# A change to a kernel

A Trainium2 kernel in raw Bass. Each change is traced through the code before it is run; then its result is given, and at the end why.

## The inputs

From the reference program:

~~~python
D_MODEL = 2048
BATCH = 1
SEQ = 256
DEPTH = 1
CHUNK = 64
HEAD_DIM = 128
SWA_Q_HEADS = 8
SWA_KV_HEADS = 2
WINDOW = 128
WINDOW_CHUNKS = WINDOW // CHUNK
SB_HEADS = 8
SB_BLOCK = 128
DN_HEADS = 8
DN_CONV = 4
SWA_Q_W = SWA_Q_HEADS * HEAD_DIM
SWA_KV_W = SWA_KV_HEADS * HEAD_DIM
SB_W = SB_HEADS * HEAD_DIM
DN_W = DN_HEADS * HEAD_DIM
IN_WIDTHS = (SWA_Q_W, SWA_KV_W, SWA_KV_W,
             SB_W, SB_W, SB_W,
             3 * DN_W, DN_HEADS, DN_HEADS, DN_W,
             D_MODEL, D_MODEL, D_MODEL)
N_IN = sum(IN_WIDTHS)
N_GROUPS = 4
EXPERTS_PER_GROUP = 8
N_EXPERTS = N_GROUPS * EXPERTS_PER_GROUP
TOP_K = 2
D_EXPERT = 512
MOE_BLOCK = 128
PLE_DIM = 256
kernel_name = "hybrid_swa_stickbreak_gdn_hiermoe"
~~~

The reference program's inputs, by name, type and shape:

~~~text
x: float32 [1, 256, 2048]
p: float32 [1, 1, 256, 256]
mix_norm: float32 [1, 2048]
w_in: float32 [1, 2048, 14864]
swa_q_norm: float32 [1, 128]
swa_k_norm: float32 [1, 128]
swa_sinks: float32 [1, 8]
sb_q_norm: float32 [1, 128]
sb_k_norm: float32 [1, 128]
dn_conv: float32 [1, 4, 3072]
dn_a_log: float32 [1, 8]
dn_dt_bias: float32 [1, 8]
dn_out_norm: float32 [1, 128]
w_branch_a: float32 [1, 1024, 2048]
w_branch_b: float32 [1, 1024, 2048]
w_branch_c: float32 [1, 1024, 2048]
w_out: float32 [1, 2048, 2048]
ffn_norm: float32 [1, 2048]
w_group: float32 [1, 2048, 4]
b_group: float32 [1, 4]
w_router: float32 [1, 2048, 32]
b_router: float32 [1, 32]
w_e_gate: float32 [1, 32, 2048, 512]
w_e_up: float32 [1, 32, 2048, 512]
w_e_down: float32 [1, 32, 512, 2048]
ple_norm: float32 [1, 2048]
w_ple_gate: float32 [1, 2048, 2048]
w_ple_proj: float32 [1, 256, 2048]
~~~

## The kernel

This version passes the check below. Parts that the changes do not touch are left out, as marked.

~~~python
import concourse.bass as bass
from concourse import mybir
from contextlib import ExitStack
F32 = mybir.dt.float32
I32 = mybir.dt.int32
ALU = mybir.AluOpType
ACT = mybir.ActivationFunctionType
AX = mybir.AxisListType
ds = bass.ds
P = 128
D = 2048
KT = D // P
S = 256
TT = S // P
CH = 64
NCH = S // CH
NH = 8
SWQ, SWK, SWV = 0, 1024, 1280
SBQ, SBK, SBV = 1536, 2560, 3584
DNQ, DNK, DNV, DNAB, DNZ = 4608, 5632, 6656, 7680, 7696
GATE = 8720
N_IN = GATE + 3 * D
NE, NG, EPG = 32, 4, 8
DE = 512
WIN = 32
NSLOT = 2 * S
PLE = 256
HS = P ** -0.5
EPS = 1e-6
BIG = 1e30
F_NGC, F_BETA, F_BEG, F_KD, F_SINK, F_EGL, F_CONV = 0, 2, 4, 6, 8, 9, 13
NF = 25
EXP_LN_SET = 6
PRO = (1, 1, 1, 1, 0, 0, 0, 0)
def hybrid_trunk(nc, x, p, mix_norm, w_in, swa_q_norm, swa_k_norm, swa_sinks, sb_q_norm, sb_k_norm, dn_conv,
# ... lines 36 to 38 left out
    with ctx:
        def sb(name, shape, dt=F32):
            return ctx.enter_context(nc.sbuf_tensor(name, shape, dt))
        sems = {}
        base = {name: (group, i) for group, names in (
            ("pool_step", ("iota", "ident", "consts")),
            ("pe_step", ("rows_bc", "abT", "ab_tok", "ksw_ss", "gc", "logits", "counts", "slots", "pT_mm")),
            ("act_step", ("x_rms", "abT_sb", "ksw_sq", "ksw_rt", "vt_sw", "ab_sp", "gc_exp", "egl", "x1_rms", "gexps",
                          "x3_rms")),
            ("dve_step", ("eps", "rb", "kT_sw", "ab_v", "g", "gc_sb", "maxes", "chosen", "windows", "jobs", "sel", "pT",
                          "x2_all"))) for i, name in enumerate(names)}
        base.update(h_tok=("x_n", 2), x3n=("x_n", 4), hT=("xnT", 8), hT_in=("xnT_in", 8), x3T=("xnT", 16),
                    x3T_in=("xnT_in", 16))
        for b in range(3):
            base[f"gfull{b}"] = (f"full{b}", 16 * (NH + PRO[b]))
            base[f"gused{b}"] = (f"used{b}", NH + PRO[b])
            base[f"bfull{b}"] = (f"full{3 + b}", 16 * (NH + PRO[3 + b]))
            base[f"bused{b}"] = (f"used{3 + b}", NH + PRO[3 + b])
            base[f"plfull{b}"] = (f"mfull{b}", 16 * NE)
        for b in range(2):
            base[f"wofull{b}"] = (f"full{6 + b}", 16 * NH)
        def sem(name):
            name = base.get(name, (name, 0))[0]
            if name not in sems:
                sems[name] = ctx.enter_context(nc.semaphore(name))
            return sems[name]
        def event(name, n):
            name, before = base.get(name, (name, 0))
            return sem(name), n + before
        ring = sb("ring", [P, 24576])
        x_tok = sb("x_tok", [P, TT, D])
        xnT = sb("xnT", [P, KT, S])
        mo = sb("mo", [P, 10240])
        hp = sb("hp", [P, 4096])
        merged = mo[:, 0:4096].rearrange("p (f s) -> p f s", f=KT)
        outs = mo[:, 4096:10240].rearrange("p (b h s) -> p b h s", b=3, h=NH)
        xs = mo[:, 0:KT * (NSLOT + WIN)].rearrange("p (t s) -> p t s", t=KT)
        Gb = hp[:, 0:2048].rearrange("p (h s) -> p h s", h=NH)
        nBb = hp[:, 2048:4096].rearrange("p (h s) -> p h s", h=NH)
        slot = [ring[:, 2048 * s:2048 * s + 2048].rearrange("p (t n) -> p t n", t=KT) for s in range(8)]
        arenas = [[ring, 16384, 24576], [mo, 0, 4096]]
        def tmp(n):
            for a in arenas:
                if a[1] + n <= a[2]:
                    a[1] += n
                    return a[0][:, a[1] - n:a[1]]
            raise MemoryError(n)
        cv, ex = tmp(768), tmp(768)
        sq_sb, r_sb, qk_sb, sq_dn, r_dn, qk_dn, vt_sw, pttt = (tmp(512) for _ in range(8))
        za, sp, am, smx, pT = (tmp(384) for _ in range(5))
# ... lines 89 to 100 left out
        head = sb("head", [P, NF, NH])
# ... lines 102 to 112 left out
        iota = sb("iota", [P, NSLOT + WIN])
        ioi = xnT[:, :, :].rearrange("p t s -> p (t s)")[:, 0:NSLOT + WIN].bitcast(I32)
        wr = sb("wr", [P, KT, NG + NE])
        lg = sb("lg", [P, TT, NG + NE])
# ... lines 117 to 124 left out
        pw = sb("pw", [P, 4])
        tail = mo[:, KT * (NSLOT + WIN):10240]
        sel = tail[:, 0:1024].rearrange("p (t s) -> p t s", t=TT)
        xw = tail[:, 0:512].rearrange("p (t s) -> p t s", t=KT)
        sw = tail[:, 512:768].rearrange("p (t s) -> p t s", t=TT)
        swT = tail[:, 768:1024].rearrange("p (t s) -> p t s", t=TT)
        hh, hT, eg = tail[:, 1024:1152], tail[:, 1152:1280], tail[:, 1280:1408]
        ysb = raw_dn[:, :, :].rearrange("p a b -> p (a b)")[:, 0:512]
        pple = xnT[:, :, :].rearrange("p t s -> p (t s)").rearrange("p (t n) -> p t n", t=TT)
        h_tok = hp[:, :].rearrange("p (t k c) -> p t k c", t=TT, k=KT)
        x_n = hp[:, :].rearrange("p (t n) -> p t n", t=TT)
        x3T = hp[:, :].rearrange("p (t s) -> p t s", t=KT)
        x3n = mo[:, 0:4096].rearrange("p (t n) -> p t n", t=TT)
        dump = mo[:, 4096:6144]
        br_slot = [hp[:, 1024 * b:1024 * b + 1024].rearrange("p (t n) -> p t n", t=8) for b in range(3)]
        wo_slot = [ring[:, 8192 * (b + 1):8192 * (b + 2)].rearrange("p (t n) -> p t n", t=KT) for b in range(2)]
        m_flat = [ring[:, 4096 * i:4096 * i + 4096].rearrange("p (a n) -> p a n", a=1) for i in range(6)]
        m_gu = [ring[:, 4096 * i:4096 * i + 4096].rearrange("p (t n) -> p t n", t=8) for i in range(4)]
        m_down = [ring[:, 4096 * i:4096 * i + 4096].rearrange("p (a t n) -> p a t n", a=1, t=2) for i in (4, 5)]
        pl_slot = [ring[:, 8192 * i:8192 * i + 8192].rearrange("p (t n) -> p t n", t=KT) for i in range(3)]
        esig = [ring[:, 6144 + 256 * b:6400 + 256 * b] for b in range(3)]
        macc = ring[:, 6912:7168]
        pe_e = [mo[:, 8192 + 512 * i:8704 + 512 * i] for i in range(2)]
        wpp = hp[:, :].rearrange("p (t n) -> p t n", t=2)
        pin = raw_sb
        bank = [ctx.enter_context(nc.psum_tensor(f"bank{i}", [P, 512], F32)) for i in range(8)]
        ab_psum = bank[6][:, 64:96].rearrange("p (t n) -> p t n", t=TT)
        w_in_v = w_in.rearrange("a (t p) n -> p (a t) n", p=P)
        w_br_v = [w.rearrange("a (t p) n -> p (a t) n", p=P) for w in (w_branch_a, w_branch_b, w_branch_c)]
        w_out_v = w_out.rearrange("a (t p) n -> p (a t) n", p=P)
        weg_v = w_e_gate.rearrange("a e (p t) n -> p (a e) (t n)", p=P)
        weu_v = w_e_up.rearrange("a e (p t) n -> p (a e) (t n)", p=P)
        wed_v = w_e_down.rearrange("a e (t p) n -> p (a e) t n", p=P)
        wpg_v = w_ple_gate.rearrange("a (t p) n -> p (a t) n", p=P)
        wpp_v = w_ple_proj.rearrange("a (t p) n -> p (a t) n", p=P)
        out_v = out.rearrange("a (t p) n -> p (a t) n", p=P)
        def tile_cols(s, h):
            return (SBQ, SBK, DNQ, DNK, DNV, SBV, DNZ, SWQ)[s] + h * P
# ... lines 163 to 165 left out
        def _(sp):
            sp.dma_start(x_tok[:], x.rearrange("a (t p) n -> p (a t) n", p=P)).then_inc(sem("x_in"), 16)
            small = [(ng[:], mix_norm.rearrange("a (t p) -> p (a t)", p=P)),
                     (abw[:], w_in_v[:, :, DNAB:DNAB + 16]),
# ... lines 170 to 184 left out
            for s, c in enumerate((SWK, SWK + P, SWV, SWV + P)):
                sp.dma_start(slot[s], w_in_v[:, :, c:c + P]).then_inc(sem(f"full{s}"), 16)
            for s in range(8):
                if PRO[s]:
                    sp.wait_ge(*event(f"used{s}", 1))
                sp.dma_start(slot[s], w_in_v[:, :, ds(tile_cols(s, 0), P)]).then_inc(sem(f"full{s}"), 16)
            with sp.Fori(1, NH) as h:
                for s in range(8):
                    sp.wait_ge(*event(f"used{s}", h + PRO[s]))
                    sp.dma_start(slot[s], w_in_v[:, :, ds(tile_cols(s, 1) + (h - 1) * P, P)]).then_inc(sem(f"full{s}"), 16)
            for b in range(3):
                sp.wait_ge(*event(f"used{b}", NH + PRO[b]))
                sp.dma_start(slot[b], w_in_v[:, :, GATE + b * D:GATE + b * D + P]).then_inc(sem(f"gfull{b}"), 16)
            sp.wait_ge(*event("decays_used", NH))
            for b in range(3):
                sp.dma_start(br_slot[b], w_br_v[b][:, :, 0:P]).then_inc(sem(f"bfull{b}"), 16)
            for s in range(4, 8):
                sp.wait_ge(*event(f"used{s}", NH))
            sp.dma_start(wo_slot[0], w_out_v[:, :, 0:512]).then_inc(sem("wofull0"), 16)
            with sp.Fori(1, KT) as f:
                for b in range(3):
                    sp.wait_ge(*event(f"gused{b}", f))
                    sp.dma_start(slot[b], w_in_v[:, :, ds(GATE + b * D + f * P, P)]).then_inc(sem(f"gfull{b}"), 16)
                    sp.wait_ge(*event(f"bused{b}", f))
                    sp.dma_start(br_slot[b], w_br_v[b][:, :, ds(P + (f - 1) * P, P)]).then_inc(sem(f"bfull{b}"), 16)
            sp.wait_ge(*event("head", NH + 1))
            sp.dma_start(wo_slot[1], w_out_v[:, :, 512:1024]).then_inc(sem("wofull1"), 16)
            for b in range(3):
                sp.wait_ge(*event(f"gused{b}", KT))
            def expert_piece(i, e):
                if i < 2:
                    return sp.dma_start(m_flat[i], weg_v[:, ds(e, 1), i * 4096:i * 4096 + 4096])
                if i < 4:
                    return sp.dma_start(m_flat[i], weu_v[:, ds(e, 1), (i - 2) * 4096:(i - 2) * 4096 + 4096])
                return sp.dma_start(m_down[i - 4], wed_v[:, ds(e, 1), 2 * (i - 4):2 * (i - 4) + 2, :])
            sp.wait_ge(*event("merged", KT))
            expert_piece(0, 0).then_inc(sem("mfull0"), 16)
            expert_piece(1, 0).then_inc(sem("mfull1"), 16)
            for n in range(2, 4):
                sp.wait_ge(*event("wo_mm", 2 * (n - 1)))
                sp.dma_start(wo_slot[n - 2], w_out_v[:, :, n * 512:n * 512 + 512]).then_inc(sem(f"wofull{n - 2}"), 16)
            for i in range(2, 6):
                sp.wait_ge(*event("wo_mm", 6 + 2 * ((i - 2) // 2)))
                expert_piece(i, 0).then_inc(sem(f"mfull{i}"), 16)
            sp.wait_ge(*event("gathered", KT))
            for j in range(TT):
                sp.dma_start(pin[:, j, :], p.rearrange("l a (t p) n -> p (l a t) n", p=P)[:, j, :]).then_inc(sem("p_in"), 16)
            sp.dma_start(wpp[:], wpp_v).then_inc(sem("p_in"), 16)
            with sp.Fori(1, NE) as e:
                for i in range(6):
                    sp.wait_ge(*event(f"mused{i}", e))
                    expert_piece(i, e).then_inc(sem(f"mfull{i}"), 16)
            for n in range(4):
                s = n % 3
                if n < 3:
                    sp.wait_ge(*event(f"mused{2 * s}", NE))
                    sp.wait_ge(*event(f"mused{2 * s + 1}", NE))
                else:
                    sp.wait_ge(*event("gple_done", 2))
                sp.dma_start(pl_slot[s], wpg_v[:, :, n * 512:n * 512 + 512]).then_inc(sem(f"plfull{s}"), 16)
            for n in range(4):
                for t in range(TT):
                    sp.wait_ge(*event("result", 2 * n + t + 1))
                    sp.dma_start(out_v[:, t, n * 512:n * 512 + 512], x_tok[:, t, n * 512:n * 512 + 512])\
                      .then_inc(sem("stored"), 16)
            sp.wait_ge(*event("stored", 16 * 4 * TT))
        @block.gpsimd
        def _(pool):
            sel_ = pool.affine_select
            pool.iota(ioi, pattern=[[1, NSLOT + WIN]], base=0, channel_multiplier=0)
            pool.memset(ident[:], 0.0)
            pool.memset(ones[:], 1.0)
            pool.memset(nones[:], -1.0)
            pool.memset(capsb[:], 0.0)
            pool.memset(capdn[:], 0.0)
            pool.memset(masksw[:], 0.0)
            pool.drain()
            pool.tensor_copy(iota[:], ioi).then_inc(sem("iota"), 1)
            sel_(out=ident[:], in_=ident[:], compare_op=ALU.not_equal, fill=1.0, base=0, pattern=[[-1, P]],
                 channel_multiplier=1).then_inc(sem("ident"), 1)
            sel_(out=negL[:], in_=nones[:], compare_op=ALU.is_ge, fill=0.0, base=0, pattern=[[-1, P]], channel_multiplier=1)
            sel_(out=upper[:], in_=ones[:], compare_op=ALU.is_gt, fill=0.0, base=0, pattern=[[1, P]], channel_multiplier=-1)
            for b in (0, 2):
                sel_(out=capsb[:, b, :], in_=capsb[:, b, :], compare_op=ALU.is_gt, fill=-BIG, base=0,
                     pattern=[[1, P]], channel_multiplier=-1)
            sel_(out=capdn[:], in_=capdn[:], compare_op=ALU.is_ge, fill=-BIG, base=0, pattern=[[1, P]], channel_multiplier=-1)
            sel_(out=nmask[:], in_=nones[:], compare_op=ALU.is_gt, fill=0.0, base=0, pattern=[[1, P]], channel_multiplier=-1)
            sel_(out=cumc[:], in_=ones[:], compare_op=ALU.is_ge, fill=0.0, base=0, pattern=[[1, P]], channel_multiplier=-1)
            sel_(out=sufc[:], in_=ones[:], compare_op=ALU.is_gt, fill=0.0, base=0, pattern=[[-1, P]], channel_multiplier=1)
            pool.drain()
            pool.memset(capdn[0:CH, CH:P], -BIG)
            pool.memset(nmask[0:CH, CH:P], 0.0)
            pool.memset(cumc[0:CH, CH:P], 0.0)
            pool.drain()
            pool.memset(sufc[CH:P, 0:CH], 0.0)
            pool.memset(masksw[CH:P, 1, CH:P], -BIG)
            pool.drain()
            pool.memset(masksw[0:CH, 0, CH:P], -BIG)
            pool.memset(masksw[0:CH, 2, CH:P], -BIG)
            pool.drain()
            pool.memset(masksw[:, 1, 0:CH], -BIG)
            pool.tensor_scalar(desc[:, 0:NG], iota[:, 0:NG], -1.0, float(NG), ALU.mult, ALU.add)
            pool.tensor_scalar(desc[:, NG:NG + NE], iota[:, 0:NE], -1.0, float(NE), ALU.mult, ALU.add)
            pool.tensor_scalar(thr[:], iota[0:NE, 0:8], float(WIN), float(WIN), ALU.mult, ALU.add)
            pool.drain().then_inc(sem("consts"), 1)
        @block.tensor
        def _(pe):
            mm = pe.matmul
            pe.wait_ge(*event("small_in", 16 * 20))
            pe.wait_ge(*event("consts", 1))
            mm(bank[6][:, 0:60], ones[0:1, :], rows[0:1, 0:60], start=True, stop=True).then_inc(sem("rows_bc"), 1)
            pe.wait_ge(*event("ident", 1))
            def transposes(src, ready, evac, base):
                for i in range(8):
                    t, k = i // 4, 4 * (i % 4)
                    if i % 4 == 0:
                        pe.wait_ge(*event(ready, base // 4 + t + 1))
                    if i >= 4:
                        pe.wait_ge(*event(evac, base + i - 3))
                    for j in range(4):
                        m = pe.transpose(bank[2 + i % 4][:, j * P:j * P + P], src(t, k + j), ident[:])
                    m.then_inc(sem(evac + "_in"), 1)
            transposes(lambda t, k: x_n[:, t, k * P:k * P + P], "x_n", "xnT", 0)
            pe.wait_ge(*event("xnT", 8))
            for k in range(KT):
                m = mm(bank[7][0:16, 0:S], abw[:, k, :], xnT[:, k, :], start=(k == 0), stop=(k == KT - 1))
            m.then_inc(sem("abT"), 1)
            def tile_T(b, c0, w, part=0, n=KT):
                for k in range(part, part + n):
                    m = mm(b[:, c0:c0 + S], w[:, k, :], xnT[:, k, :], start=(k == 0), stop=(k == KT - 1))
                return m
            def tile_tok(b, c0, w, part=0, n=2 * KT):
                for i in range(part, part + n):
                    t, k = i // KT, i % KT
                    m = mm(b[:, c0 + t * P:c0 + t * P + P], xnT[:, k, t * P:t * P + P], w[:, k, :],
                           start=(k == 0), stop=(k == KT - 1))
                return m
            for g in range(2):
                pe.wait_ge(*event(f"full{g}", 16))
                tile_T(bank[0], g * S, slot[g]).then_inc(sem(f"used{g}"), 1)
            pe.wait_ge(*event("abT_sb", 1))
            pe.wait_ge(*event("rb", 1))
# ... lines 327 to 329 left out
            for g in range(2):
                pe.wait_ge(*event(f"full{2 + g}", 16))
                tile_tok(bank[1], g * S, slot[2 + g]).then_inc(sem(f"used{2 + g}"), 1)
            pe.wait_ge(*event("ksw_sq", 1))
            mm(bank[2][:], ones[:], sq_sb, start=True, stop=True).then_inc(sem("ksw_ss"), 1)
# ... lines 335 to 343 left out
            TILE_TOK = (5,)
            def dense(h, q):
                s, part = q // 4, q % 4
                b = bank[s % 2]
                if part == 0:
                    pe.wait_ge(*event(f"full{s}", (h + 1 + PRO[s]) * 16))
                    if s >= 2:
                        pe.wait_ge(*event(f"raw{s - 2}", h + 1))
# ... lines 352 to 357 left out
                if part == 3:
                    m.then_inc(sem(f"used{s}"), 1)
            def mix(m, n, dense):
                for q in range(4):
# ... lines 362 to 446 left out
                for c in range(NCH):
# ... lines 448 to 452 left out
                    if c:
                        pe.wait_ge(*event("dn_state", 3 * n - 3 + c))
                        m_ = mm(bank[6][r, t * P:t * P + P], nwT[:, cc], state, start=False, stop=True)
                    m_.then_inc(sem("dn_v"), 1)
                    if c:
                        mm(bank[4][:, cc], state, eG[:, cc], start=True, stop=False)
                    dense(22 + 2 * c)
                    pe.wait_ge(*event("dn_vn", 4 * n - 3 + c))
# ... lines 461 to 467 left out
                    dense(23 + 2 * c)
                dense(30)
                dense(31)
                pe.wait_ge(*event("dn_osq", n))
                mm(bank[2][:, 0:S], ones[:], sq_dn[:, 0:S], start=True, stop=True).then_inc(sem("dn_oss"), 1)
            pe.wait_ge(*event("kT_sw", 1))
            pe.wait_ge(*event("vt_sw", 1))
            for q in range(32):
                dense(0, q)
            with pe.Fori(1, NH) as h:
                mix(h - 1, h, lambda q: dense(h, q))
            mix(NH - 1, NH, lambda q: None)
            pe.wait_ge(*event("head", NH + 1))
            def gates(f, first):
                for b in range(3):
                    pe.wait_ge(*event(f"gfull{b}", (f + 1) * 16))
                    if not first:
                        pe.wait_ge(*event("merged", f))
                    for k in range(KT):
                        m = mm(bank[b][:, 0:S], slot[b][:, k, :], xnT[:, k, :], start=(k == 0), stop=(k == KT - 1))
                    m.then_inc(sem(f"gused{b}"), 1)
                    pe.wait_ge(*event(f"bfull{b}", (f + 1) * 16))
                    for k in range(8):
                        m = mm(bank[3 + b][:, 0:S], br_slot[b][:, k, :], outs[:, b, k, :], start=(k == 0), stop=(k == 7))
                    m.then_inc(sem(f"bused{b}"), 1)
            gates(0, True)
            with pe.Fori(1, KT) as f:
                gates(f, False)
            pe.wait_ge(*event("merged", KT))
            for n in range(4):
                for t in range(TT):
                    i = 2 * n + t
                    if t == 0:
                        pe.wait_ge(*event(f"wofull{n % 2}", 16 * (n // 2 + 1)))
                    if i >= 2:
                        pe.wait_ge(*event("x1", i - 1))
                    for k in range(KT):
                        m = mm(bank[6 + t][:], merged[:, k, t * P:t * P + P], wo_slot[n % 2][:, k, :],
                               start=(k == 0), stop=(k == KT - 1))
                    m.then_inc(sem("wo_mm"), 1)
            transposes(lambda t, k: h_tok[:, t, k, :], "h_tok", "hT", 0)
            pe.wait_ge(*event("hT", 8))
            for t in range(TT):
                for k in range(KT):
                    m = mm(bank[6][:, t * 36:t * 36 + 36], xnT[:, k, t * P:t * P + P], wr[:, k, :],
                           start=(k == 0), stop=(k == KT - 1))
            m.then_inc(sem("logits"), 1)
            pe.wait_ge(*event("chosen", 1))
            O = rt[:, 6]
            mm(bank[7][:, 0:32], upper[:], O[:, 0, :], start=True, stop=False, skip_group_check=True)
            mm(bank[7][:, 32:64], upper[:], O[:, 1, :], start=False, stop=False, skip_group_check=True)
            mm(bank[7][:, 32:64], ones[:], O[:, 0, :], start=False, stop=False, skip_group_check=True)
            mm(bank[6][0:NE, 128:256], O[:, 0, :], ones[:], start=True, stop=False)
            mm(bank[6][0:NE, 128:256], O[:, 1, :], ones[:], start=False, stop=True).then_inc(sem("counts"), 1)
            pe.wait_ge(*event("windows", 1))
            for t in range(TT):
                mm(bank[7][:, t * 32:t * 32 + 32], cntb, upper[0:NE, 0:NE], start=False, stop=(t == 1),
                   skip_group_check=True)
            mm(bank[2][:, 0:32], cntb, upper[0:NE, 0:NE], start=True, stop=True)
# ... lines 527 to 535 left out
            def combine(v, t):
                if t == 0:
                    pe.wait_ge(*event("y", v))
                pe.wait_ge(*event("x2", 2 * v - 1 + t))
                for j in range(4):
                    m = mm(bank[4 + j][:], swT[32 * j:32 * j + 32, t, :], ysb[32 * j:32 * j + 32, :], start=True, stop=True)
                return m
# ... lines 543 to 580 left out
            def expert(e, e1):
                more = pe.value_load(jobs[0:1, 0, ds(e, 1)], min_val=0, max_val=7)
                w0 = pe.value_load(jobs[0:1, 1, ds(e, 1)], min_val=0, max_val=64)
                with pe.If(more > 0):
                    with pe.Fori(0, more) as w:
                        window(w0 + w + 1, e1 * 16, False)
                window(w0 + more + 1, e1 * 16, True)
# ... lines 588 to 607 left out
            for t in range(TT):
                combine(w0 + more + 2, t).then_inc(sem("c_mm"), 1)
            transposes(lambda t, k: x3n[:, t, k * P:k * P + P], "x3n", "x3T", 0)
            pe.wait_ge(*event("x3T", 8))
# ... lines 612 to 621 left out
        def bc(ap, shape):
            return ap.to_broadcast(shape)
        @block.scalar
        def _(act):
            def f(out, in_, func, **kw):
                return act.activation(out, in_, func, **kw)
            def load_exp_ln():
                act.add_instruction(mybir.InstLoadActFuncSet(act_func_set_id=EXP_LN_SET, name=nc.get_next_instruction_name(),
                                                             engine=mybir.EngineType.Activation))
            def inverse_root(to, of, scale):
                f(to, of, ACT.Ln, scale=scale, bias=epsb[:, 0:1])
                act.drain()
                return f(to, to, ACT.Exp, scale=-0.5)
            load_exp_ln()
            def mean_squares(ready):
                for t in range(TT):
                    f(dump, x_tok[:, t, :], ACT.Square, accum_out=rs2[:, t:t + 1])
                    act.drain()
                inverse_root(rs2[:, 4:6], rs2[:, 0:2], 1.0 / D).then_inc(sem(ready), 1)
            act.wait_ge(*event("x_in", 16))
            act.wait_ge(*event("eps", 1))
            mean_squares("x_rms")
            act.wait_ge(*event("abT", 1))
            f(abT[0:16, :], bank[7][0:16, 0:S], ACT.Copy).then_inc(sem("abT_sb"), 1)
            act.wait_ge(*event("used1", 1))
            f(sq_sb, bank[0][:], ACT.Square).then_inc(sem("ksw_sq"), 1)
            act.wait_ge(*event("ksw_ss", 1))
            inverse_root(r_sb, bank[2][:], 1.0 / P).then_inc(sem("ksw_rt"), 1)
            act.wait_ge(*event("used3", 1))
            f(vt_sw, bank[1][:].rearrange("p (g n) -> p g n", g=2), ACT.Copy).then_inc(sem("vt_sw"), 1)
            act.wait_ge(*event("ab_v", 1))
            f(gt[:, 1, :], gt[:, 0, :], ACT.Abs)
# ... lines 654 to 663 left out
            for i in range(0, 8, 2):
                act.wait_ge(*event("diag_mm", i + 1))
                t, hq = i // 4, (i // 2) % 2
                f(Gb[:, 4 * hq:4 * hq + 4, t * P:t * P + P], bank[4][:].rearrange("p (h n) -> p h n", h=4), ACT.Copy)
                act.drain().then_inc(sem("Gb"), 1)
            f(head[:, F_EGL:F_EGL + 4, :], Gb.rearrange("p h (c s) -> p c h s", c=NCH)[:, :, :, CH - 1], ACT.Exp)\
                .then_inc(sem("egl"), 1)
            def evacuate(s, h):
                to = (raw_sb[:, 0, :], raw_sb[:, 1, :], raw_dn[:, 0, 3:], raw_dn[:, 1, 3:], raw_dn[:, 2, 3:], None,
                      raw_z, raw_sw)[s]
                act.wait_ge(*event(f"used{s}", h + 1 + PRO[s]))
                if s == 5:
                    i = f(v_sb, bank[s % 2][:, 0:S].rearrange("p (t n) -> p t n", t=TT), ACT.Copy)
                else:
                    i = f(to, bank[s % 2][:, 0:S], ACT.Copy)
                i.then_inc(sem(f"raw{s}"), 1)
            def mix(n, evac):
                act.drain()
                act.wait_ge(*event("head", n))
                f(sq_sb, raw_sb[:, :, :].rearrange("p a s -> p (a s)"), ACT.Square).then_inc(sem("sb_sq"), 1)
                f(sq_sw, raw_sw, ACT.Square)
# ... lines 685 to 723 left out
                act.wait_ge(*event("dn_p", n))
                f(pm, bank[7][:, 0:S], ACT.Copy).then_inc(sem("dn_roundp"), 1)
                act.wait_ge(*event("sw_prT", n))
                f(pT, bank[4][:, 0:384], ACT.Copy).then_inc(sem("sw_pT"), 1)
                for r in range(5):
                    act.wait_ge(*event("dn_sqr", 6 * n - 5 + r))
                    f(pm, bank[7][:, 0:S], ACT.Copy).then_inc(sem("dn_roundp"), 1)
                    if r == 0:
                        evac(3)
                        act.wait_ge(*event("sw_av", n))
                        f(outs[:, 0, ds(n - 1, 1), :].rearrange("p a s -> p (a s)"), bank[5][:, 0:S], ACT.Copy)\
                            .then_inc(sem("sw_out"), 1)
                    if r == 4:
                        evac(4)
                    if r == 2:
                        act.wait_ge(*event("sb_av", n))
                        f(outs[:, 1, ds(n - 1, 1), :].rearrange("p a s -> p (a s)"), bank[5][:, S:2 * S], ACT.Copy)\
                            .then_inc(sem("sb_out"), 1)
                act.wait_ge(*event("dn_w", n))
                f(nwT, bank[7][:, 0:S], ACT.Copy, scale=-1.0).then_inc(sem("dn_nw"), 1)
                evac(5)
                act.wait_ge(*event("dn_sz", n))
                evac(6)
                act.wait_ge(*event("dn_ds", 4 * n))
                f(sq_dn[:, 0:S], bank[4][:, 0:S], ACT.Square).then_inc(sem("dn_osq"), 1)
                evac(7)
                act.wait_ge(*event("dn_oss", n))
                inverse_root(r_dn[:, 0:S], bank[2][:, 0:S], 1.0 / P).then_inc(sem("dn_ort"), 1)
            for s in range(8):
                evacuate(s, 0)
            with act.Fori(1, NH) as h:
                mix(h, lambda s: evacuate(s, h))
            mix(NH, lambda s: None)
            def gates(f1):
                for b in range(3):
                    act.wait_ge(*event(f"gused{b}", f1))
                    f(esig[b], bank[b][:, 0:S], ACT.Sigmoid).then_inc(sem(f"gsig{b}"), 1)
            gates(1)
            with act.Fori(2, KT + 1) as f1:
                act.wait_ge(*event("merged", f1 - 1))
                gates(f1)
            load_exp_ln()
            act.wait_ge(*event("x1", 8))
            mean_squares("x1_rms")
            act.wait_ge(*event("maxes", 1))
            f(rsm[:, 8, :], rsm[:, 7, :], ACT.Exp)
            for t in range(TT):
                f(lg[:, t, 0:NG], lg[:, t, 0:NG], ACT.Exp, bias=rsm[:, 6, t:t + 1], accum_out=rsm[:, 9, t:t + 1])
            act.drain().then_inc(sem("gexps"), 1)
            for k in range(1, KT, 2):
                act.wait_ge(*event("gather_mm", k + 1))
                act.wait_ge(*event("gathered", k))
                f(xs[:, k, 0:NSLOT], bank[2 + k % 4][:], ACT.Copy, scale=ngf[:, k:k + 1]).then_inc(sem("gathered"), 1)
            def window(v):
                act.wait_ge(*event("gate_mm", v))
                f(eg, bank[0][:, 0:P], ACT.Sigmoid).then_inc(sem("gate_sig"), 1)
                act.wait_ge(*event("swT_mm", v))
                f(swT, bank[2][:, 0:S].rearrange("p (t n) -> p t n", t=TT), ACT.Copy).then_inc(sem("swT"), 1)
                act.wait_ge(*event("hT_mm", v))
                f(hT, bank[2][:, S:S + P], ACT.Copy).then_inc(sem("hidT"), 1)
                act.wait_ge(*event("y_mm", v))
                f(ysb, bank[3][:], ACT.Copy).then_inc(sem("y"), 1)
            act.wait_ge(*event("jobs", 1))
            with act.Fori(0, NE) as e:
                more = act.value_load(jobs[0:1, 0, ds(e, 1)], min_val=0, max_val=7)
                w0 = act.value_load(jobs[0:1, 1, ds(e, 1)], min_val=0, max_val=64)
                with act.Fori(0, more + 1) as w:
                    window(w0 + w + 1)
                act.drain().then_inc(sem("mused5"), 1)
            load_exp_ln()
            act.wait_ge(*event("x2_all", 1))
# ... lines 795 to 801 left out
        def _(dve):
            tt, ts, stt = dve.tensor_tensor, dve.tensor_scalar, dve.scalar_tensor_tensor
            def nxt():
                dve.drain()
# ... lines 806 to 818 left out
            def evac_T(to, evac, g):
                for i in range(8):
                    t, k = i // 4, 4 * (i % 4)
                    dve.wait_ge(*event(evac + "_in", i + 1))
                    tt(to[:, k:k + 4, t * P:t * P + P], bank[2 + i % 4][:].rearrange("p (k n) -> p k n", k=4),
                       bc(g[:, k:k + 4].unsqueeze(2), [P, 4, P]), ALU.mult).then_inc(sem(evac), 1)
            dve.wait_ge(*event("x_rms", 1))
            for t in range(TT):
                ts(x_n[:, t, :], x_tok[:, t, :], rs2[:, 4 + t:5 + t], None, ALU.mult).then_inc(sem("x_n"), 1)
            evac_T(xnT, "xnT", ng)
            dve.wait_ge(*event("ksw_rt", 1))
# ... lines 830 to 847 left out
            def diag(i):
                t, hq, kind = i // 4, (i // 2) % 2, i % 2
                src = g_(6) if kind == 0 else head[:, F_BETA:F_BETA + 2, :]
                tt((cv, ex)[i % 2][:, 0:512].rearrange("p (h n) -> p h n", h=4),
                   bc(ident[:].unsqueeze(1), [P, 4, P]), bc(src[:, t, 4 * hq:4 * hq + 4].unsqueeze(2), [P, 4, P]),
                   ALU.mult).then_inc(sem("diag"), 1)
            def neg_beta(i):
                t, hq = i // 4, (i // 2) % 2
                tt(nBb[:, 4 * hq:4 * hq + 4, t * P:t * P + P], bank[5][:].rearrange("p (h n) -> p h n", h=4),
                   bc(nmask[:].unsqueeze(1), [P, 4, P]), ALU.mult).then_inc(sem("diag_bc"), 1)
# ... lines 858 to 872 left out
            dve.wait_ge(*event("vt_sw", 1))
            dve.drain().then_inc(sem("head"), 1)
            def mix(n):
                one = ds(n - 1, 1)
# ... lines 877 to 902 left out
                G = Gb[:, one, :].rearrange("p a s -> p (a s)")
# ... lines 904 to 962 left out
                stt(outs[:, 2, one, :].rearrange("p a s -> p (a s)"), bank[4][:, 0:S], gains[:, 4:5], r_dn[:, 0:S],
                    ALU.mult, ALU.mult).then_inc(sem("head"), 1)
            with dve.Fori(1, NH) as h:
                mix(h)
            mix(NH)
            def gates(f1, at_):
                for b in range(3):
                    dve.wait_ge(*event(f"gsig{b}", f1))
                    dve.wait_ge(*event(f"bused{b}", f1))
                    i = tt(esig[b], esig[b], bank[3 + b][:, 0:S], ALU.mult)
                    if b:
                        nxt()
                        to = macc if b == 1 else merged[:, at_, :].rearrange("p a s -> p (a s)")
                        i = tt(to, esig[b], esig[0] if b == 1 else macc, ALU.add)
                i.then_inc(sem("merged"), 1)
            dve.wait_ge(*event("head", NH + 1))
            gates(1, ds(0, 1))
            with dve.Fori(2, KT + 1) as f1:
                gates(f1, ds(f1 - 1, 1))
            for i in range(8):
                n, t = i // 2, i % 2
                dve.wait_ge(*event("wo_mm", i + 1))
                o = x_tok[:, t, n * 512:n * 512 + 512]
                tt(o, o, bank[6 + t][:], ALU.add).then_inc(sem("x1"), 1)
            dve.wait_ge(*event("x1_rms", 1))
            for t in range(TT):
                ts(h_tok[:, t, :, :], x_tok[:, t, :].rearrange("p (c k) -> p k c", k=KT), rs2[:, 4 + t:5 + t], None,
                   ALU.mult).then_inc(sem("h_tok"), 1)
            evac_T(xnT, "hT", ngf)
            dve.wait_ge(*event("logits", 1))
            R = lambda i: rsm[:, i, :]
            b8 = lambda i, w: bc(rsm[:, i, :].unsqueeze(2), [P, TT, w])
            lp = bank[6][:, 0:72].rearrange("p (t n) -> p t n", t=TT)
            tt(lg[:], lp, bc(rb[:, 24:60].unsqueeze(1), [P, TT, 36]), ALU.add)
            nxt()
            g4 = rt[:, 0, :, 0:NG]
            dve.tensor_reduce(R(0), lg[:, :, 0:NG], AX.X, ALU.max)
            nxt()
            tt(g4, lg[:, :, 0:NG], b8(0, NG), ALU.is_equal)
# ... lines 1002 to 1009 left out
            gm = rt[:, 1, :, 0:NG]
            ts(gm, g4, 1.0, BIG, ALU.subtract, ALU.mult)
            nxt()
            el = rt[:, 2]
# ... lines 1014 to 1020 left out
            nxt()
            def first_max(m, first, one_hot, scratch):
                dve.tensor_reduce(R(m), el, AX.X, ALU.max)
                nxt()
                tt(scratch, el, b8(m, NE), ALU.is_equal)
                nxt()
                tt(scratch, scratch, bc(desc[:, NG:].unsqueeze(1), [P, TT, NE]), ALU.mult)
                nxt()
                dve.tensor_reduce(R(first), scratch, AX.X, ALU.max)
                nxt()
                tt(one_hot, bc(desc[:, NG:].unsqueeze(1), [P, TT, NE]), b8(first, NE), ALU.is_equal)
                nxt()
# ... lines 1033 to 1036 left out
            first_max(4, 5, oh2, rt[:, 5])
            tt(R(7), R(4), R(2), ALU.subtract).then_inc(sem("maxes"), 1)
            O = rt[:, 6]
            tt(O, oh1, oh2, ALU.add).then_inc(sem("chosen"), 1)
# ... lines 1041 to 1065 left out
            dve.tensor_copy(jobs[0:1, 1, :], bank[2][0:1, 32:64])
            ts(jobs[0:1, 0, :], bank[2][0:1, 64:96], 1.0, None, ALU.subtract).then_inc(sem("jobs"), 1)
            nxt()
            ts(posw[:, 0:2, :], rt[:, 9], 1.0, None, ALU.subtract)
# ... lines 1070 to 1096 left out
            dve.memset(ysb, 0.0)
            dve.drain().then_inc(sem("y"), 1)
            dve.engine_nop().then_inc(sem("hidden"), 1)
            dve.engine_nop().then_inc(sem("x2"), 1)
            dve.wait_ge(*event("gathered", KT))
            def add(v, t):
                dve.wait_ge(*event("c_mm", 2 * v - 1 + t))
                for j in range(4):
                    o = x_tok[:, t, j * 512:j * 512 + 512]
                    i = tt(o, o, bank[4 + j][:], ALU.add)
                i.then_inc(sem("x2"), 1)
# ... lines 1108 to 1132 left out
            for t in range(TT):
                add(w0 + more + 2, t)
            dve.drain().then_inc(sem("x2_all"), 1)
            dve.wait_ge(*event("x3_rms", 1))
            for t in range(TT):
                ts(x3n[:, t, :], x_tok[:, t, :], rs2[:, 4 + t:5 + t], None, ALU.mult).then_inc(sem("x3n"), 1)
            evac_T(x3T, "x3T", ngp)
            for i in range(8):
# ... lines 1141 to 1144 left out
                nxt()
                tt(x_tok[:, t, c], x_tok[:, t, c], pe_e[i % 2], ALU.add).then_inc(sem("result"), 1)
_INS = ["x", "p", "mix_norm", "w_in", "swa_q_norm", "swa_k_norm", "swa_sinks", "sb_q_norm", "sb_k_norm", "dn_conv",
        "dn_a_log", "dn_dt_bias", "dn_out_norm", "w_branch_a", "w_branch_b", "w_branch_c", "w_out", "ffn_norm",
        "w_group", "b_group", "w_router", "b_router", "w_e_gate", "w_e_up", "w_e_down", "ple_norm", "w_ple_gate",
        "w_ple_proj"]
def kernel(**inputs):
# ... lines 1152 to 1156 left out
    for name in _INS:
        a = _np.ascontiguousarray(inputs[name])
        arrays[f"in_{name}"] = a
        args.append(nc.dram_tensor(f"in_{name}", a.shape, mybir.dt.from_np(a.dtype), kind="ExternalInput").ap())
    args.append(nc.dram_tensor("out_0", (1, S, D), F32, kind="ExternalOutput").ap())
# ... lines 1162 to 1165 left out
~~~

## The check

Each version is built for the chip and then run in the instruction-level simulator with its race detector on. The run must end, and the outputs must be finite and agree with the reference within bounds. A version can fail by a data race, a semaphore race, a deadlock, NaN or inf, wrong values, a read of memory that it has not written, or a refusal by the build. The simulator fills memory that was never written with NaN and refuses most reads of bytes that still belong to an earlier tile.

## Change 1, to the kernel above

~~~diff
--- before.py
+++ after.py
@@ -2,6 +2,7 @@
 from concourse import mybir
 from contextlib import ExitStack
 F32 = mybir.dt.float32
+F32R = mybir.dt.float32r
 I32 = mybir.dt.int32
 ALU = mybir.AluOpType
 ACT = mybir.ActivationFunctionType
@@ -57,6 +58,7 @@
             base[f"plfull{b}"] = (f"mfull{b}", 16 * NE)
         for b in range(2):
             base[f"wofull{b}"] = (f"full{6 + b}", 16 * NH)
+        base["wofull2"], base["wofull3"] = ("full0", 16 * (NH + PRO[0] + KT)), ("full6", 16 * (NH + 1))
         def sem(name):
             name = base.get(name, (name, 0))[0]
             if name not in sems:
@@ -65,8 +67,11 @@
         def event(name, n):
             name, before = base.get(name, (name, 0))
             return sem(name), n + before
+        ring_at = -(-nc.sbuf_base // 32) * 32
         ring = sb("ring", [P, 24576])
+        x_tok_at = -(-nc.sbuf_base // 32) * 32
         x_tok = sb("x_tok", [P, TT, D])
+        xnT_at = -(-nc.sbuf_base // 32) * 32
         xnT = sb("xnT", [P, KT, S])
         mo = sb("mo", [P, 10240])
         hp = sb("hp", [P, 4096])
@@ -137,13 +142,17 @@
         x3n = mo[:, 0:4096].rearrange("p (t n) -> p t n", t=TT)
         dump = mo[:, 4096:6144]
         br_slot = [hp[:, 1024 * b:1024 * b + 1024].rearrange("p (t n) -> p t n", t=8) for b in range(3)]
-        wo_slot = [ring[:, 8192 * (b + 1):8192 * (b + 2)].rearrange("p (t n) -> p t n", t=KT) for b in range(2)]
+        xh = nc.alloc_sbuf_tensor_at("xh", [P, KT, S], F32R, offset=x_tok_at)
+        xl = nc.alloc_sbuf_tensor_at("xl", [P, KT, S], F32R, offset=xnT_at)
+        gh = [nc.alloc_sbuf_tensor_at(f"gh{b}", [P, KT, P], F32R, offset=ring_at + 8192 * (3 + b)) for b in range(3)]
+        gl = [nc.alloc_sbuf_tensor_at(f"gl{b}", [P, KT, P], F32R, offset=ring_at + 8192 * b) for b in range(3)]
+        wo_slot = [ring[:, c:c + 8192].rearrange("p (t n) -> p t n", t=KT) for c in (16384, 8192, 0, 16384)]
         m_flat = [ring[:, 4096 * i:4096 * i + 4096].rearrange("p (a n) -> p a n", a=1) for i in range(6)]
         m_gu = [ring[:, 4096 * i:4096 * i + 4096].rearrange("p (t n) -> p t n", t=8) for i in range(4)]
         m_down = [ring[:, 4096 * i:4096 * i + 4096].rearrange("p (a t n) -> p a t n", a=1, t=2) for i in (4, 5)]
         pl_slot = [ring[:, 8192 * i:8192 * i + 8192].rearrange("p (t n) -> p t n", t=KT) for i in range(3)]
-        esig = [ring[:, 6144 + 256 * b:6400 + 256 * b] for b in range(3)]
-        macc = ring[:, 6912:7168]
+        esig = [ring[:, 12288 + 256 * b:12544 + 256 * b] for b in range(3)]
+        macc = ring[:, 13056:13312]
         pe_e = [mo[:, 8192 + 512 * i:8704 + 512 * i] for i in range(2)]
         wpp = hp[:, :].rearrange("p (t n) -> p t n", t=2)
         pin = raw_sb
@@ -198,8 +207,7 @@
             sp.wait_ge(*event("decays_used", NH))
             for b in range(3):
                 sp.dma_start(br_slot[b], w_br_v[b][:, :, 0:P]).then_inc(sem(f"bfull{b}"), 16)
-            for s in range(4, 8):
-                sp.wait_ge(*event(f"used{s}", NH))
+            sp.wait_ge(*event("head", NH + 1))
             sp.dma_start(wo_slot[0], w_out_v[:, :, 0:512]).then_inc(sem("wofull0"), 16)
             with sp.Fori(1, KT) as f:
                 for b in range(3):
@@ -207,24 +215,22 @@
                     sp.dma_start(slot[b], w_in_v[:, :, ds(GATE + b * D + f * P, P)]).then_inc(sem(f"gfull{b}"), 16)
                     sp.wait_ge(*event(f"bused{b}", f))
                     sp.dma_start(br_slot[b], w_br_v[b][:, :, ds(P + (f - 1) * P, P)]).then_inc(sem(f"bfull{b}"), 16)
-            sp.wait_ge(*event("head", NH + 1))
-            sp.dma_start(wo_slot[1], w_out_v[:, :, 512:1024]).then_inc(sem("wofull1"), 16)
-            for b in range(3):
-                sp.wait_ge(*event(f"gused{b}", KT))
             def expert_piece(i, e):
                 if i < 2:
                     return sp.dma_start(m_flat[i], weg_v[:, ds(e, 1), i * 4096:i * 4096 + 4096])
                 if i < 4:
                     return sp.dma_start(m_flat[i], weu_v[:, ds(e, 1), (i - 2) * 4096:(i - 2) * 4096 + 4096])
                 return sp.dma_start(m_down[i - 4], wed_v[:, ds(e, 1), 2 * (i - 4):2 * (i - 4) + 2, :])
+            for b in range(3):
+                sp.wait_ge(*event(f"gused{b}", KT))
             sp.wait_ge(*event("merged", KT))
-            expert_piece(0, 0).then_inc(sem("mfull0"), 16)
-            expert_piece(1, 0).then_inc(sem("mfull1"), 16)
-            for n in range(2, 4):
-                sp.wait_ge(*event("wo_mm", 2 * (n - 1)))
-                sp.dma_start(wo_slot[n - 2], w_out_v[:, :, n * 512:n * 512 + 512]).then_inc(sem(f"wofull{n - 2}"), 16)
-            for i in range(2, 6):
-                sp.wait_ge(*event("wo_mm", 6 + 2 * ((i - 2) // 2)))
+            sp.dma_start(wo_slot[1], w_out_v[:, :, 512:1024]).then_inc(sem("wofull1"), 16)
+            sp.dma_start(x_tok[:], x.rearrange("a (t p) n -> p (a t) n", p=P)).then_inc(sem("x_in"), 16)
+            sp.dma_start(wo_slot[2], w_out_v[:, :, 1024:1536]).then_inc(sem("wofull2"), 16)
+            sp.wait_ge(*event("wo_mm", 2))
+            sp.dma_start(wo_slot[3], w_out_v[:, :, 1536:2048]).then_inc(sem("wofull3"), 16)
+            for i in (2, 3, 0, 1, 4, 5):
+                sp.wait_ge(*event("wo_mm", (6, 4, 8)[i // 2]))
                 expert_piece(i, 0).then_inc(sem(f"mfull{i}"), 16)
             sp.wait_ge(*event("gathered", KT))
             for j in range(TT):
@@ -287,6 +293,19 @@
             pool.tensor_scalar(desc[:, NG:NG + NE], iota[:, 0:NE], -1.0, float(NE), ALU.mult, ALU.add)
             pool.tensor_scalar(thr[:], iota[0:NE, 0:8], float(WIN), float(WIN), ALU.mult, ALU.add)
             pool.drain().then_inc(sem("consts"), 1)
+            pool.wait_ge(*event("x_n", TT))
+            pool.wait_ge(*event("xnT", 8))
+            pool.tensor_copy(xh[:], xnT[:])
+            pool.drain()
+            pool.wait_ge(*event("used7", NH))
+            pool.tensor_tensor(xl[:], xnT[:], xh[:], ALU.subtract).then_inc(sem("x_lo"), 1)
+            def gates_lo(f):
+                for b in range(3):
+                    pool.wait_ge(*event("g_hi", 3 * f + b + 1))
+                    pool.tensor_tensor(gl[b][:], slot[b], gh[b][:], ALU.subtract).then_inc(sem("g_lo"), 1)
+            gates_lo(0)
+            with pool.Fori(1, KT) as f:
+                gates_lo(f)
         @block.tensor
         def _(pe):
             mm = pe.matmul
@@ -480,16 +499,23 @@
             pe.wait_ge(*event("head", NH + 1))
             def gates(f, first):
                 for b in range(3):
-                    pe.wait_ge(*event(f"gfull{b}", (f + 1) * 16))
+                    pe.wait_ge(*event("g_hi", 3 * f + b + 1))
+                    if not first:
+                        pe.wait_ge(*event(f"gsig{b}", f))
+                    for k in range(KT):
+                        mm(bank[b][:, 0:S], gh[b][:, k, :], xh[:, k, :], start=(k == 0), stop=False)
+                        mm(bank[b][:, 0:S], gh[b][:, k, :], xl[:, k, :], start=False, stop=False)
+                    pe.wait_ge(*event("g_lo", 3 * f + b + 1))
+                    for k in range(KT):
+                        m = mm(bank[b][:, 0:S], gl[b][:, k, :], xh[:, k, :], start=False, stop=(k == KT - 1))
+                    m.then_inc(sem(f"gused{b}"), 1)
+                    pe.wait_ge(*event(f"bfull{b}", (f + 1) * 16))
                     if not first:
                         pe.wait_ge(*event("merged", f))
-                    for k in range(KT):
-                        m = mm(bank[b][:, 0:S], slot[b][:, k, :], xnT[:, k, :], start=(k == 0), stop=(k == KT - 1))
-                    m.then_inc(sem(f"gused{b}"), 1)
-                    pe.wait_ge(*event(f"bfull{b}", (f + 1) * 16))
                     for k in range(8):
                         m = mm(bank[3 + b][:, 0:S], br_slot[b][:, k, :], outs[:, b, k, :], start=(k == 0), stop=(k == 7))
                     m.then_inc(sem(f"bused{b}"), 1)
+            pe.wait_ge(*event("x_lo", 1))
             gates(0, True)
             with pe.Fori(1, KT) as f:
                 gates(f, False)
@@ -498,11 +524,11 @@
                 for t in range(TT):
                     i = 2 * n + t
                     if t == 0:
-                        pe.wait_ge(*event(f"wofull{n % 2}", 16 * (n // 2 + 1)))
+                        pe.wait_ge(*event(f"wofull{n}", 16))
                     if i >= 2:
                         pe.wait_ge(*event("x1", i - 1))
                     for k in range(KT):
-                        m = mm(bank[6 + t][:], merged[:, k, t * P:t * P + P], wo_slot[n % 2][:, k, :],
+                        m = mm(bank[6 + t][:], merged[:, k, t * P:t * P + P], wo_slot[n][:, k, :],
                                start=(k == 0), stop=(k == KT - 1))
                     m.then_inc(sem("wo_mm"), 1)
             transposes(lambda t, k: h_tok[:, t, k, :], "h_tok", "hT", 0)
@@ -754,14 +780,25 @@
             with act.Fori(1, NH) as h:
                 mix(h, lambda s: evacuate(s, h))
             mix(NH, lambda s: None)
-            def gates(f1):
+            def gate_hi(b, t):
+                act.wait_ge(*event(f"gfull{b}", 16 * (t + 1)))
+                f(gh[b][:], slot[b], ACT.Copy).then_inc(sem("g_hi"), 1)
+            def gates(f1, more):
                 for b in range(3):
                     act.wait_ge(*event(f"gused{b}", f1))
                     f(esig[b], bank[b][:, 0:S], ACT.Sigmoid).then_inc(sem(f"gsig{b}"), 1)
-            gates(1)
-            with act.Fori(2, KT + 1) as f1:
+                    if more:
+                        gate_hi(b, f1)
+            for s in (3, 4, 5):
+                act.wait_ge(*event(f"used{s}", NH + PRO[s]))
+            for b in range(3):
+                gate_hi(b, 0)
+            gates(1, True)
+            with act.Fori(2, KT) as f1:
                 act.wait_ge(*event("merged", f1 - 1))
-                gates(f1)
+                gates(f1, True)
+            act.wait_ge(*event("merged", KT - 1))
+            gates(KT, False)
             load_exp_ln()
             act.wait_ge(*event("x1", 8))
             mean_squares("x1_rms")
@@ -983,6 +1020,8 @@
                 n, t = i // 2, i % 2
                 dve.wait_ge(*event("wo_mm", i + 1))
                 o = x_tok[:, t, n * 512:n * 512 + 512]
+                if i == 0:
+                    dve.wait_ge(*event("x_in", 32))
                 tt(o, o, bank[6 + t][:], ALU.add).then_inc(sem("x1"), 1)
             dve.wait_ge(*event("x1_rms", 1))
             for t in range(TT):
~~~

### Trace

1. Diff, hunk by hunk.
 - `F32R` is added. `wofull2` is based on `full0`, `wofull3` on `full6`.
 - `ring_at`, `x_tok_at`, `xnT_at` record addresses. New aliases: `xh` on x_tok, `xl` on xnT, `gh` on ring slots 3–5, `gl` on slots 0–2.
 - `wo_slot` becomes four ring ranges; `esig` and `macc` move to 12288..13312.
 - SP: `wo_slot[0]` now waits for `head`; `wo_slot` 1–3, an x_tok reload and the first expert pieces are reordered.
 - Pool: writes xh, xl and gl, raising `x_lo` and `g_lo`.
 - PE: gates become three F32R products, waiting on `g_hi`, `g_lo`, `gsig`; the `merged` wait moves lower; `wofull{n}` is used.
 - ACT: `gate_hi` writes gh. DVE: waits `x_in` 32.

2. Shapes and bytes. xh and xl are 16*256 = 4096 words, as x_tok (2*2048) and xnT are. gh[b] begins at byte 8192*(3+b), word 2048*(3+b): slots 3, 4, 5, each 16*128 = 2048 words. gl[b] lies exactly on slot[b]. esig and macc lie in slot 6 and meet no gh. The aliases take no new space. The addresses are taken just before each `sb`, rounded to 32; whether the allocator rounds alike is builder behaviour not printed.

3. Is x_tok free when Pool writes xh? Its readers are the ACT squares, which finish before `x_rms`, and the DVE products that raise `x_n`. Pool waits `x_n` 2 and `xnT` 8. The printed mix lines do not touch x_tok. Its next use is `x1`, after a reload. This closes on `pool.wait_ge(*event("x_n", TT))`.

4. Is xnT free when xl replaces it? PE reads it in the projections and in `dense`, whose last use at h = 7 is q = 31, s = 7, part 3, raising `used7`. PRO[7] is 0, so the count is 8 = NH. The TensorE page of the Trainium skill states that matmuls complete in program order, so 8 covers slots 0–6 also. PE's gates no longer read xnT as F32. Pool's xh is drained before the subtraction, and each Q7 core reads its own partitions. PE waits `x_lo` 1. The parts of mix left out are not guessed at.

5. Could ACT write gh over live weights? `act.wait_ge(*event(f"used{s}", NH + PRO[s]))` waits for 9, 8, 8 on slots 3, 4, 5, the final uses of h = 7. bused0..2 share those semaphores, but they rise only after PE has passed `g_hi`, which follows these waits, so no foreign increment meets them.

6. First gate trip. SP loads slot 0 after used0 9; full0 goes 144 to 160. ACT waits 16 + 144 = 160, copies to gh0, g_hi = 1; b = 1 and 2 give 2 and 3. Pool waits 1, subtracts gh0 from slot 0 in place, g_lo = 1. PE waits g_hi 1, runs 32 products, waits g_lo 1, runs 16 more, gused0 = 1. The group begins at k = 0 with start and ends on the last gl product; bank 0 carries no second group.

7. Second trip: can the DMA overwrite slot 0 too soon? SP waits gused0 1, which follows PE's reads of gl0, Pool's g_lo and ACT's copy. ACT's `gate_hi(0, 1)` waits full0 176 and gused0 1, so gh0 is also free. It raises g_hi to 4, and PE at f = 1 waits 3*1+0+1 = 4. Bank 0 is rewritten after gsig0 1; only ACT reads it. Banks 3–5 still wait `merged` 1 before the branch product. All counts agree.

8. A middle and last trip, tested for a cycle. At f1 = 8 ACT waits merged 7, which needs gsig 7 and bused 7. The gsig come from the previous ACT trip. PE at f = 6 needed g_hi 19..21, raised in ACT's gates(6). ACT's gate_hi in gates(7) needs SP's load f = 7, which needs gused 7 and, between banks, bused 7; PE reaches these without any later ACT step. The ACT loop ends at f1 = 15, writing g_hi 46..48; PE f = 15 and Pool f = 15 wait up to 48. gates(16, False) then raises the final gsig. No cycle forms.

9. esig moved to slot 6: is anything still there? ACT writes esig0 after gused0 1, which PE raises after its last dense read. Reuse of esig waits `merged` f1-1, as do the final gates.

10. `wo_slot[0]` is words 16384..24576, the temporaries. It is loaded at head 9, earlier than the old load of that range in SP order. The last mix ends with sq_dn to PE, dn_oss, ACT's r_dn, dn_ort and the DVE `stt` that raises `head`; earlier work on those queues precedes it, ScalarE and VectorE being strict FIFO per the skill. The gates use none of that range now. This closes for the printed lines.

11. `wo_slot[1]` covers slots 4–7 with gh1, gh2, esig; `wo_slot[2]` covers gl and gh0. Both follow gused 16 on all three and merged 16. The x_tok reload follows the same waits, so xh is dead. `wo_slot[3]` follows wo_mm 2, when n = 0 has been read. Semaphores: full6 is 128, then 144, then 160, and `wofull3` waits 16 + 144 = 160. full0 ends the gates at 16*(9+16) = 400, so `wofull2` waits 416. DVE waits x_in 32 before the first add, and SP issues that load before it waits for wo_mm 2.

12. Expert pieces: i = 2, 3 on 8192..16384 wait wo_mm 4 (n = 1 done); 0, 1 on 0..8192 wait 6 (n = 2); 4, 5 wait 8 (n = 3). Each mfull still gains one 16.

13. Legality and values. Pool touches SBUF only; ACT Copy is in every table set. PE takes F32R for both operands and writes fp32. Dropping gl·xl costs a second-order term provided the F32R writes round; if only the matmul rounds, the gates keep the single-pass F32R error. The Trainium skill does not say how F32R is rounded. Three semaphores are added to a total that cannot be formed.

14. Weighing. No printed line leaves a hazard or a wrong count. The riskiest new access is gl written in place over slot[b], closed by `g_hi` before it and `gused{b}` after it. What remains is F32R rounding and the build's treatment of the overlaid tensors. The forecast is that the version passes.

Verdict before the run: it passes the check (chance of passing: 77 in 100).

### Result

The version passed the check.

## Why change 1 passed

A near version was refused by the build:

~~~text
AssertionError: SBUF tensor gh0_51 offset=41057 not aligned to 32
  line 1201, in kernel: hybrid_trunk(nc, *args)
  line 147, in hybrid_trunk: gh = [nc.alloc_sbuf_tensor_at(f"gh{b}", [P, KT, P], F32R, offset=ring_at + 8192 * (3 + b)) for b in range(3)]
~~~

From that version to this one:

~~~diff
--- before.py
+++ after.py
@@ -68,9 +68,9 @@
             name, before = base.get(name, (name, 0))
             return sem(name), n + before
-        ring_at = nc.sbuf_base
+        ring_at = -(-nc.sbuf_base // 32) * 32
         ring = sb("ring", [P, 24576])
-        x_tok_at = nc.sbuf_base
+        x_tok_at = -(-nc.sbuf_base // 32) * 32
         x_tok = sb("x_tok", [P, TT, D])
-        xnT_at = nc.sbuf_base
+        xnT_at = -(-nc.sbuf_base // 32) * 32
         xnT = sb("xnT", [P, KT, S])
         mo = sb("mo", [P, 10240])
~~~

The most fragile point is the overlay of new tensors on old storage by computed address. `alloc_sbuf_tensor_at` takes a byte offset, so `ring_at` must be a legal start and must also equal where `sb("ring", ...)` places the ring.

The near version used `ring_at = nc.sbuf_base`. Its message gives gh0 offset 41057. With b = 0 the added term is 8192*3 = 24576, so `ring_at` was 16481, which is 1 past 16480 = 515*32. The build refused it: the rule that such an offset must be a multiple of 32 comes from the message, not from a skill page.

The lines that differ round up: `-(-nc.sbuf_base // 32) * 32` turns 16481 into 16512. Every 8192 step is itself a multiple of 32, so gh and gl are all aligned. One slot is 2048 words of 4 bytes, 8192 bytes, so gh0 to gh2 fall on slots 3 to 5 and gl0 to gl2 on slots 0 to 2.

The earlier xh and xl lines raised no error in the near run. The ring has 98304 bytes, 3072*32, so 16481 plus its length would still be 1 past a multiple of 32; the missing error fits an allocator that itself starts the ring at a multiple of 32. That the allocator places the ring at 16512 is likely; no printed line shows it, but the passing run agrees with it. A run on a chip was not run.

The trace in hindsight. Step 2 held the deciding place: it saw the rounding to 32 and left the allocator's agreement open as "builder behaviour not printed". It did not derive that an unrounded base is refused. The build's acceptance settles the alignment, and the passing outputs make agreement of the addresses likely.

The offsets, the 144, 160 and 400 on full0, g_hi up to 48 and the three new semaphores all stand.

Steps 4 and 10 rested partly on mix lines left out. Step 13's doubt, whether a write to F32R rounds, stays open: the pass shows only that the error is within the check's bounds.

To carry over. When a tensor is overlaid at an offset computed from `nc.sbuf_base`, check in bytes that the offset is a multiple of 32 and that the base is rounded before the first overlaid buffer is allocated, so that both start at the same place.
